# A change to a kernel

A Trainium2 kernel in raw Bass. Each change is traced through the code before it is run; then its result is given, and at the end why.

## The inputs

From the reference program:

~~~python
D_MODEL = 1024
BATCH = 1
SEQ = 256
DEPTH = 2
HEAD_DIM = 64
NSA_HEADS = 8
NSA_GROUPS = 2
CMP_BLOCK = 32
CMP_STRIDE = 16
CMP_HIDDEN = 256
SEL_BLOCK = 64
SEL_TOPK = 8
NSA_WINDOW = 512
SWA_HEADS = 8
SWA_GROUPS = 2
SWA_WINDOW = 128
FOX_HEADS = 8
FOX_GATE_BIAS = 3.0
Q_BLOCK = 128
REL_BUCKETS = 32
REL_MAX_DIST = 128
D_FF = 2816
N_BRANCH = 3
LN_EPS = 1e-5
DN_ALPHA = (2 * DEPTH) ** 0.25
DN_BETA = (8 * DEPTH) ** -0.25
W_A = NSA_HEADS * HEAD_DIM
KV_A = NSA_GROUPS * HEAD_DIM
W_B = SWA_HEADS * HEAD_DIM
KV_B = SWA_GROUPS * HEAD_DIM
W_C = FOX_HEADS * HEAD_DIM
D_IN = W_A + 6 * KV_A + 3 * NSA_HEADS + W_B + 2 * KV_B + 3 * W_C + FOX_HEADS
N_MIXERS = 2
SSD_D_INNER = 2 * D_MODEL
SSD_HEAD_DIM = 64
SSD_N_HEADS = SSD_D_INNER // SSD_HEAD_DIM
SSD_N_GROUPS = 4
SSD_HEADS_PER_GROUP = SSD_N_HEADS // SSD_N_GROUPS
SSD_D_STATE = 128
SSD_D_CONV = 4
SSD_CHUNK = 128
SSD_CONV_DIM = SSD_D_INNER + 2 * SSD_N_GROUPS * SSD_D_STATE
ATT_HEAD_DIM = 64
ROPE_THETA = 500000.0
def setup_inputs(seed=0):
    out = dict(first_inputs(seed))
    for name, value in second_inputs(seed + 1).items():
        if name != "x":
            out[name + "_2"] = value
    return out
def setup_inputs(seed=0):
    import zlib
    import numpy as np
    out = dict(_drawn_inputs(seed))
    spreads = {}
    factors = {'cmp_pe_k': 28.302,
     'cmp_pe_v': 5.167,
     'swa_sinks': 7.675,
     'fox_b_f': 39.64,
     'b_gate': 51.826,
     'ssd_conv_b_2': 3.151,
     'ssd_d_2': 30.103,
     'ssd_norm_w_2': 5.033,
     'moe_b_router_group_2': 18.366,
     'moe_b_router_expert_2': 6.492}
    for name, (base, spread) in spreads.items():
        noise = np.random.default_rng([zlib.crc32(name.encode()), seed]).standard_normal(out[name].shape)
        drawn = base * np.exp(spread * noise) if base else spread * noise
        out[name] = jnp.asarray(drawn.astype(out[name].dtype))
    for name, factor in factors.items():
        out[name] = (out[name] * factor).astype(out[name].dtype)
    return out
~~~

## The kernel

This version passes the check below. Parts that the changes do not touch are left out, as marked.

~~~python
from contextlib import ExitStack
import numpy as np
import concourse.bass as bass
from concourse import mybir
F32 = mybir.dt.float32
F32R = mybir.dt.float32r
I32 = mybir.dt.int32
ALU = mybir.AluOpType
ACT = mybir.ActivationFunctionType
AX = mybir.AxisListType.X
P = 128
D = 1024
S = 256
KT = D // P
# ... lines 15 to 29 left out
BODY = 4
UNITS = 4
UNIT = SLOT // 2
# ... lines 33 to 37 left out
    def __init__(self, sem, credit=0):
        self.sem = sem
        self.base = credit
        self.issued = credit
    def one(self):
        self.issued += 1
        return 1
    def at(self, n):
        return self.base + n
class Chain:
    def __init__(self, sem):
        self.sem = sem
# ... lines 50 to 62 left out
        self.issued = RING
# ... lines 64 to 83 left out
        self.issued = max(self.issued, upto)
# ... lines 85 to 118 left out
class Core:
    def __init__(self, nc, ctx, a, out):
# ... lines 121 to 129 left out
        self.xT = sb("xT", [P, KT, S])
        self.norm = sb("norm_params", [P, 2, D])
        self.E = sb("bias_tiles", [P, 17 * 384])
# ... lines 133 to 137 left out
        self.taken = 0
        self.etaken = 0
        self.ps = ctx.enter_context(nc.psum_tensor("ps", [P, 8, 512], F32))
        self.scratch = nc.dram_tensor("bias_scratch", [16, 512], F32, kind="Internal").ap()
        self.slots_dram = nc.dram_tensor("slots_scratch", [DEPTH, EXPERTS, S], F32, kind="Internal").ap()
        self.over = ctx.enter_context(nc.sbuf_tensor("slots_overrun", [1, 1], I32))
        self.lent = 0
        self.open_arena()
        ctx.callback(self.close_arena)
        self.gates_dram = nc.dram_tensor("gates_scratch", [DEPTH, EXPERTS, S], F32, kind="Internal").ap()
# ... lines 148 to 154 stand in the diff
        self.h_full = self.counted("hidden_full", credit=4)
        self.stat = self.counted("variance_ready")
        self.std = self.counted("std_ready")
        self.x_hi = self.counted("x_upper_parts_ready")
        self.x_split = self.counted("x_parts_ready")
# ... lines 160 to 182 left out
        self.aux_pe = self.counted("aux_tensor_steps")
        self.aux_act = self.counted("aux_scalar_steps")
        self.aux_dve = self.counted("aux_vector_steps")
        self.stored = self.counted("stores_landed")
# ... lines 187 to 194 left out
    def open_arena(self):
        self.arena_scope = ExitStack()
        self.arena = self.arena_scope.enter_context(self.nc.sbuf_tensor(f"arena_{self.lent}", [P, 14600], F32))
        self.taken = 0
# ... lines 199 to 201 left out
    def counted(self, name, credit=0):
        s = Signal(self.ctx.enter_context(self.nc.semaphore(name)), credit)
        self.counts.append(s)
        return s
    def next_stage(self):
        for s in self.counts:
            s.base = s.issued
    def take(self, n):
        v = self.arena[:, self.taken:self.taken + n]
        self.taken += n
        assert self.taken <= 14600, self.taken
        return v
    def etake(self, n):
        v = self.E[:, self.etaken:self.etaken + n]
# ... lines 216 to 218 left out
def window(view, offset, dims):
    return bass.AP(view.tensor, view.offset + offset, [view.ap[0]] + dims)
def setup_stage(c):
    nc, a, ps = c.nc, c.a, c.ps
    c.taken = 0
    rb = c.take(16)
# ... lines 225 to 233 stand in the diff
        @block.sync
        def _(sp):
            sp.dma_start(c.x[:, :, :], a["x"][0].rearrange("(t p) n -> p t n", p=P)).then_inc(c.small.sem, 16)
            sp.dma_start(c.ident[:, :], a["c_ident"]).then_inc(c.small.sem, 16)
# ... lines 238 to 244 stand in the diff
            s.issue(sp, RING + AHEAD)
        @block.scalar
# ... lines 247 to 268 stand in the diff
            dve.memset(c.zeros[:, :], 0.0)
            dve.memset(c.tiny[:, 2:3], 0.0).then_inc(s.used, RING)
            dve.memset(c.tiny[:, 3:4], 0.0).then_inc(c.h_full.sem, 4)
            dve.memset(c.tiny[:, 8:9], 0.0).then_inc(c.units_done.sem, UNITS)
            dve.memset(c.tiny[:, 4:8], 0.0).then_inc(c.setup_dve.sem, 1)
            dve.wait_ge(c.setup_pe.sem, 1)
            dve.tensor_tensor(brow[0:16, :], ps[0:16, 7, :], bmask[0:16, :], ALU.add).then_inc(c.setup_dve.sem, 1)
            dve.wait_ge(c.setup_pe.sem, 2)
            for t in range(TT):
# ... lines 278 to 287 stand in the diff
    def __init__(self, c, chunks, source):
        self.chunks = chunks
        self.source = source
        self.loops = chunks // BODY
# ... lines 292 to 296 left out
def issue_mlp(s, sp, mlp):
    p0 = mlp.pos
    s.issue(sp, p0 + RING)
    if mlp.loops > 1:
        with sp.Fori(1, mlp.loops) as i:
            for q in range(RING):
                sp.wait_ge(s.used, i * RING + (p0 + q - RING + 1))
                into, src = mlp.source(q, i)
# ... lines 305 to 311 stand in the diff
            return scope.enter_context(c.nc.sbuf_tensor(f"{name}_{c.lent}", shape, dtype))
        w_parts = [[sb(f"weight_{part}_{b}", [P, UNIT]) for part in ("upper", "lower")] for b in range(UNITS)]
        x_parts = [sb(f"x_{part}", [P, KT, S]) for part in ("upper", "lower")]
# ... lines 315 to 324 stand in the diff
    TURN = 2 * BODY
    def units(n):
        order = ((0, 0), (1, 0), (0, 1), (1, 1), (2, 0), (2, 1))
        return [(3 * n + q, half, (6 * n + u) % UNITS) for u, (q, half) in enumerate(order)]
# ... lines 329 to 331 left out
    def part(b, which, slot):
        v = w_parts[b][which][:, :]
        return v if slot % 3 == 2 else cols8(v)
    def bodies(eng, emit):
        if mlp.loops:
            with eng.Fori(0, mlp.loops) as i:
                for n in range(BODY):
                    emit(i, n)
        for n in range(mlp.tail):
            emit(mlp.loops, n)
# ... lines 342 to 347 stand in the diff
            for b in range(4):
                z = pe.matmul(ps[:, b, :], c.zeros[0:1, 0:P], c.zeros[0:1, :], start=True, stop=False)
                if b == 0 and mlp.pad:
                    z.then_inc(s.used, mlp.pad)
            def chunk(i, n):
                for u, (slot, half, b) in enumerate(units(n)):
                    pe.wait_ge(c.w_split.sem, i * 6 * BODY + c.w_split.at(6 * n + u + 1))
                    w = [part(b, which, slot) for which in range(2)]
                    if u < 4:
# ... lines 357 to 359 left out
                        for k in range(KT):
                            for of_w, of_x in PARTS:
                                mm = pe.matmul(ps[:, 4 + m % 4, u % 2 * S:(u % 2 + 1) * S], w[of_w][:, k, :],
                                               x_parts[of_x][:, k, :], start=(k == 0 and (of_w, of_x) == PARTS[0]),
                                               stop=(k == KT - 1 and (of_w, of_x) == PARTS[-1]))
                    else:
                        pe.wait_ge(c.h_full.sem, i * TURN + c.h_full.at(2 * n + half + 1))
                        for t in range(TT):
                            for cols in range(2):
                                for of_w, of_h in PARTS:
# ... lines 370 to 387 stand in the diff
            def chunk(i, n):
                for u, (slot, half, b) in enumerate(units(n)):
                    if half == 0:
                        act.wait_ge(s.landed[slot], i * 16 + slots0[slot])
                    act.wait_ge(c.units_done.sem, i * 6 * BODY + c.units_done.at(6 * n + u - UNITS + 1))
                    act.activation(part(b, 0, slot), source(slot, half), ACT.Copy).then_inc(c.w_hi.sem, 1)
                for j in range(2):
                    m = 2 * n + j
# ... lines 396 to 401 stand in the diff
            def chunk(i, n):
                for u, (slot, half, b) in enumerate(units(n)):
                    dve.wait_ge(c.w_hi.sem, i * 6 * BODY + c.w_hi.at(6 * n + u + 1))
                    dve.tensor_tensor(part(b, 1, slot), source(slot, half), part(b, 0, slot).bitcast(F32),
                                      ALU.subtract).then_inc(c.w_split.sem, 1)
                for j in range(2):
# ... lines 408 to 410 left out
                    upper = dve.tensor_tensor(h_parts[0][:, j, :], up, sg[m % 2][:, :], ALU.mult)
                    if j == 0:
                        upper.then_inc(s.used, 3)
                    dve.tensor_tensor(hid[m % 2][:, :], up, sg[m % 2][:, :], ALU.mult).then_inc(c.h_hi.sem, 1)
# ... lines 415 to 427 stand in the diff
        act.dma_start(c.norm[:, 0, :], gamma.partition_broadcast(P)).then_inc(c.norm_loaded.sem, 16)
        act.dma_start(c.norm[:, 1, :], beta.partition_broadcast(P)).then_inc(c.norm_loaded.sem, 16)
        c.norm_loaded.issued += 32
    return load
def norm_stage(c, weight, last=False):
    nc, ps, s = c.nc, c.ps, c.stream
    c.taken = 0
# ... lines 435 to 437 left out
    with nc.Block() as block:
        @block.sync
        def _(sp):
            if last:
                for t in range(TT):
                    sp.wait_ge(c.x_new.sem, c.x_new.at(t + 1))
                    sp.dma_start(c.out[0, t * P:(t + 1) * P, :], c.x[:, t, :]).then_inc(c.stored.sem, 16)
                sp.wait_ge(c.stored.sem, c.stored.at(32))
        @block.vector
        def _(dve):
# ... lines 448 to 457 left out
            for t in range(TT):
                dve.wait_ge(c.std.sem, c.std.at(t + 1))
                ch.link(dve, dve.reciprocal(rstd[:, t, 0:1], rstd[:, t, 1:2]))
                ch.link(dve, dve.tensor_scalar(c.x[:, t, :], c.x[:, t, :], mv[:, t, 0:1], rstd[:, t, 0:1], ALU.subtract, ALU.mult))
# ... lines 462 to 466 left out
        def _(act):
            for t in range(TT):
                act.wait_ge(c.stat.sem, c.stat.at(t + 1))
                act.activation(rstd[:, t, 1:2], rstd[:, t, 0:1], ACT.Sqrt).then_inc(c.std.sem, c.std.one())
            if not last:
                for t in range(TT):
                    act.wait_ge(c.xT_ps.sem, c.xT_ps.at(t + 1))
                    act.activation(c.xT[:, :, t * P:(t + 1) * P],
                                   ps[:, 4 + 2 * t:6 + 2 * t, :].rearrange("p b (k n) -> p (b k) n", k=4), ACT.Copy)
        @block.tensor
        def _(pe):
            if not last:
                for t in range(TT):
                    pe.wait_ge(c.x_new.sem, c.x_new.at(t + 1))
                    for k in range(KT):
                        m = pe.transpose(ps[:, 4 + 2 * t + k // 4, (k % 4) * P:(k % 4 + 1) * P],
                                         c.x[:, t, k * P:(k + 1) * P], c.ident[:, :])
                    m.then_inc(c.xT_ps.sem, c.xT_ps.one())
# ... lines 485 to 488 left out
    def __init__(self, products, copy, engine, needs=(), frees=0):
        self.products = products
        self.copy = copy
# ... lines 492 to 494 left out
def run_projections(c, groups, pe=None, act=None, dve=None, banks=(4, 5, 6, 7), owed=0):
# ... lines 496 to 500 left out
    for g, grp in enumerate(groups):
# ... lines 502 to 518 left out
        if grp.engine == "act" and act is not None:
            act.wait_ge(c.proj_full.sem, c.proj_full.at(g + 1))
            grp.copy(act, bank).then_inc(c.by_act.sem, c.by_act.one())
        if grp.engine == "dve" and dve is not None:
            dve.wait_ge(c.proj_full.sem, c.proj_full.at(g + 1))
            grp.copy(dve, bank).then_inc(c.by_dve.sem, c.by_dve.one())
# ... lines 525 to 528 left out
def copier(dst, src):
    def copy(eng, bank):
        if eng.engine == mybir.EngineType.Activation:
            return eng.activation(dst, src(bank), ACT.Copy)
        return eng.tensor_copy(dst, src(bank))
# ... lines 534 to 539 left out
    def __init__(self, q, k, nk, bias, values, extra=None, sink=None):
# ... lines 541 to 544 left out
        self.values = values
        self.extra = extra
        self.sink = sink
def attention_stage(c, units, raw, nm, lsum, before=None):
    nc, ps, s = c.nc, c.ps, c.stream
# ... lines 550 to 645 left out
def transpose_mix(c, rows, outT, n):
# ... lines 647 to 655 left out
    def scalar(act):
        for g in range(n // 2):
            act.wait_ge(c.mixT_ps.sem, c.mixT_ps.at(g + 1))
            act.activation(outT[:, 2 * g:2 * g + 2, :], c.ps[:, 4 + g % 4, :].rearrange("p (f n) -> p f n", f=2),
                           ACT.Copy).then_inc(c.mixT.sem, c.mixT.one())
# ... lines 661 to 696 left out
    c.taken = 0
# ... lines 698 to 721 left out
def mix_projection_stage(c, plan, b, l):
# ... lines 723 to 729 left out
    def kv_tile(pos, ik, iv):
# ... lines 731 to 733 left out
        vals = Group(lambda bank: [[(bank[:, t * P:(t + 1) * P], c.xT[:, k, t * P:(t + 1) * P], w[:, k, P:2 * P])
# ... lines 735 to 737 left out
    def compress_input():
        w = cols8(s.slot(plan.cmp))
        return Group(lambda bank: [[(bank[64 * par:64 * par + 64, q * P:(q + 1) * P], w[:, k, q * HD:(q + 1) * HD],
                                     c.xT[:, k, par:S:2]) for k in range(KT)] for q in range(4) for par in range(2)],
                     copier(b["z2"], lambda bank: bank), "dve", (plan.cmp,), 1)
    def value_rows(pos, i):
        w = cols8(s.slot(pos))
        return Group(lambda bank: [[(bank[:, t * S:(t + 1) * S], c.xT[:, k, t * P:(t + 1) * P], w[:, k, :])
# ... lines 746 to 749 left out
    gf = Group(lambda bank: [[(bank[:, t * 32:(t + 1) * 32], c.xT[:, k, t * P:(t + 1) * P], wgf[:, k, 0:32])
# ... lines 751 to 758 left out
    with nc.Block() as block:
        @block.sync
        def _(sp):
            s.issue(sp, plan.cw1[0][0] + AHEAD)
        @block.tensor
        def _(pe):
            _, owed = run_projections(c, groups, pe=pe)
            settle(c, pe, owed)
        @block.scalar
        def _(act):
            for dst, src in ((b["pe"], a["c_pe"][l]), (b["bf"], a["fox_b_f"][l].partition_broadcast(P)),
                             (b["sinks"], a["swa_sinks"][l].partition_broadcast(P)), (b["bgate"], a["c_bgate"][l])):
                act.dma_start(dst, src).then_inc(c.small.sem, 16)
# ... lines 772 to 777 stand in the diff
def mix_small_stage(c, plan, b):
    nc, s, ps = c.nc, c.stream, c.ps
    z2, hidT = b["z2"], b["hidT"]
    with nc.Block() as block:
        @block.sync
        def _(sp):
            s.issue(sp, plan.proj_end + AHEAD)
        @block.tensor
        def _(pe):
            pe.wait_ge(c.small.sem, c.small.at(0))
            for v in range(2):
# ... lines 789 to 799 left out
                mm.then_inc(c.aux_pe.sem, c.aux_pe.one())
            pe.wait_ge(c.aux_dve.sem, c.aux_dve.at(3))
# ... lines 802 to 805 left out
            mm.then_inc(c.aux_pe.sem, c.aux_pe.one())
            s.ready(pe, plan.cw2)
            w2 = s.slot(plan.cw2).rearrange("p (v j n) -> p v j n", v=16, j=2)
            pe.wait_ge(c.aux_act.sem, c.aux_act.at(3))
# ... lines 810 to 817 left out
            pe.drain().then_inc(c.aux_pe.sem, c.aux_pe.one())
            pe.drain().then_inc(s.used, 1)
        @block.scalar
        def _(act):
            ch = c.act_chain
            act.wait_ge(c.aux_dve.sem, c.aux_dve.at(1))
            ch.link(act, act.activation(b["lt"][:, 1, :, :], b["lt"][:, 1, :, :], ACT.Exp, scale=-1.0))
            act.activation(b["lt"][:, 1, :, :], b["lt"][:, 1, :, :], ACT.Ln, bias=c.ones[:, 0:1]).then_inc(c.aux_act.sem, c.aux_act.one())
            for v in range(2):
                act.wait_ge(c.aux_pe.sem, c.aux_pe.at(v + 1))
# ... lines 828 to 833 left out
                ins.then_inc(c.aux_act.sem, c.aux_act.one())
# ... lines 835 to 837 left out
        def _(dve):
            ch = c.dve_chain
            dve.wait_ge(c.small.sem, c.small.at(0))
# ... lines 841 to 843 left out
            dve.scalar_tensor_tensor(b["lt"][:, 1, :, :], b["lt"][:, 0, :, :], -1.0, b["lt"][:, 0, :, :], ALU.mult, ALU.max).then_inc(c.aux_dve.sem, c.aux_dve.one())
            ch.link(dve, dve.tensor_scalar(b["sinks"], b["sinks"], -1.0, None, ALU.mult))
            dve.memset(c.tiny[:, 8:9], 0.0).then_inc(c.aux_dve.sem, c.aux_dve.one())
            dve.wait_ge(c.aux_act.sem, c.aux_act.at(1))
            dve.scalar_tensor_tensor(b["lf"], b["lt"][:, 0, :, :], 0.0, b["lt"][:, 1, :, :], ALU.min, ALU.subtract
                                     ).then_inc(c.aux_dve.sem, c.aux_dve.one())
            dve.wait_ge(c.aux_pe.sem, c.aux_pe.at(3))
            for k, sign in enumerate((1.0, -1.0)):
                dve.tensor_scalar(b["cT"][0:8, k, :], ps[0:8, 6, 0:S], sign / SCALE, None, ALU.mult)
            dve.wait_ge(c.aux_pe.sem, c.aux_pe.at(4))
# ... lines 854 to 887 left out
def mix_combine_stage(c, b):
# ... lines 889 to 893 left out
    with nc.Block() as block:
        @block.vector
        def _(dve):
            ch = c.dve_chain
            dve.tensor_tensor(es, nm[:, 24:32, :], spread(b["sinks"], 2), ALU.subtract).then_inc(c.aux_dve.sem, c.aux_dve.one())
            dve.wait_ge(c.aux_act.sem, c.aux_act.at(1))
# ... lines 900 to 919 left out
        def _(act):
            act.wait_ge(c.aux_dve.sem, c.aux_dve.at(1))
            act.activation(es, es, ACT.Exp).then_inc(c.aux_act.sem, c.aux_act.one())
            scalar(act)
        @block.tensor
        def _(pe):
            pe.wait_ge(c.mix.sem, c.mix.at(1))
            tensor(pe)
# ... lines 928 to 930 left out
    nc, s, ps = c.nc, c.stream, c.ps
# ... lines 932 to 936 left out
        def _(sp):
            s.issue(sp, plan.end + AHEAD)
# ... lines 939 to 975 left out
        def _(act):
            load_norm(act)
            for g in range(24):
                act.wait_ge(c.proj_full.sem, c.proj_full.at(g + 1))
                if g >= 2:
                    act.wait_ge(c.merged.sem, c.merged.at(g - 1))
                act.activation(sgm[g % 2], ps[:, 4 + g % 4, 0:S], ACT.Sigmoid, bias=b["bgate"][:, g:g + 1]
                               ).then_inc(c.gate_act.sem, c.gate_act.one())
        @block.vector
        def _(dve):
            ch = c.dve_chain
            for g in range(24):
                br, f = g // 8, g % 8
                dve.wait_ge(c.gate_act.sem, c.gate_act.at(g + 1))
                out = ps[:, 4 + g % 4, S:2 * S]
                if br == 0:
                    dve.tensor_tensor(mT[:, f, :], out, sgm[g % 2], ALU.mult).then_inc(c.merged.sem, c.merged.one())
                else:
                    tmp = tmps[g % 2]
                    dve.wait_ge(c.merged.sem, c.merged.at(g - 1))
                    ch.link(dve, dve.tensor_tensor(tmp, out, sgm[g % 2], ALU.mult))
                    dve.tensor_tensor(mT[:, f, :], mT[:, f, :], tmp, ALU.add).then_inc(c.merged.sem, c.merged.one())
# ... lines 998 to 1015 left out
def ssd_mixer(c, plan, load_norm):
    nc, s, ps, a = c.nc, c.stream, c.ps, c.a
    c.taken = 0
# ... lines 1019 to 1040 left out
    def z_group(i):
        w = cols8(s.slot(plan.z[i]))
        def copy(eng, bank):
            return eng.activation(zT[:, 2 * i:2 * i + 2, :], bank.rearrange("p (j n) -> p j n", j=2), ACT.Silu)
        return Group(lambda bank: [[(bank[:, j * S:(j + 1) * S], w[:, k, j * P:(j + 1) * P], c.xT[:, k, :])
                                    for k in range(KT)] for j in range(2)], copy, "act", (plan.z[i],), 1)
    with nc.Block() as block:
        @block.sync
        def _(sp):
            for dst, src in ((cols[:, 0:152], a["c_ssd"]), (dtb, a["ssd_dt_bias_2"][0].partition_broadcast(P)),
                             (alog, a["ssd_a_log_2"][0].partition_broadcast(P))):
                sp.dma_start(dst, src).then_inc(c.small.sem, 16)
            s.issue(sp, plan.proj_end + AHEAD)
# ... lines 1054 to 1097 left out
        def _(act):
            for g in range(8):
                act.wait_ge(c.proj_full.sem, c.proj_full.at(g + 1))
                act.activation(zT[:, 2 * g:2 * g + 2, :], ps[:, 4 + g % 4, :].rearrange("p (j n) -> p j n", j=2),
                               ACT.Silu).then_inc(c.by_act.sem, c.by_act.one())
            for i in range(24):
                act.wait_ge(c.by_dve.sem, c.by_dve.at(i + 1))
                act.activation(xbc[:, i, :], conv[i % 2], ACT.Silu).then_inc(c.aux_act.sem, c.aux_act.one())
        @block.vector
        def _(dve):
            ch = c.dve_chain
            dve.wait_ge(c.small.sem, c.small.at(48))
            for i in range(24):
                dve.wait_ge(c.proj_full.sem, c.proj_full.at(8 + i + 1))
                if i >= 2:
                    dve.wait_ge(c.aux_act.sem, c.aux_act.at(i - 1))
# ... lines 1114 to 1126 left out
    with nc.Block() as block:
        @block.scalar
        def _(act):
            ch = c.act_chain
            act.wait_ge(c.aux_dve.sem, c.aux_dve.at(1))
            ch.link(act, act.activation(dt1, dt1, ACT.Exp, scale=-1.0))
            act.activation(alog, alog, ACT.Exp).then_inc(c.aux_act.sem, c.aux_act.one())
            act.activation(dt1, dt1, ACT.Ln, bias=c.ones[:, 0:1]).then_inc(c.aux_act.sem, c.aux_act.one())
        @block.vector
        def _(dve):
            ch = c.dve_chain
            dve.scalar_tensor_tensor(dt1, dt, -1.0, dt, ALU.mult, ALU.max).then_inc(c.aux_dve.sem, c.aux_dve.one())
            dve.wait_ge(c.aux_act.sem, c.aux_act.at(2))
            ch.link(dve, dve.scalar_tensor_tensor(dt, dt, 0.0, dt1, ALU.max, ALU.add))
            dve.scalar_tensor_tensor(da, dt, -1.0, bass.AP(alog.tensor, alog.offset, [alog.ap[0], [0, 2], [1, 32]]),
                                     ALU.mult, ALU.mult).then_inc(c.aux_dve.sem, c.aux_dve.one())
# ... lines 1143 to 1148 left out
            for g in range(PG):
                dve.wait_ge(c.aux_pe.sem, c.aux_pe.at(g + 1))
                dve.tensor_tensor(cb[:, g, 0:S], ps[:, 4 + g % 4, 0:S], c.tri[:, 0, :], ALU.mult)
                dve.tensor_tensor(cb[:, g, S:384], ps[:, 4 + g % 4, S:384], c.tri[:, 1, P:S], ALU.mult).then_inc(c.by_dve.sem, c.by_dve.one())
            dve.wait_ge(c.aux_pe.sem, c.aux_pe.at(5))
# ... lines 1154 to 1157 left out
        def _(pe):
# ... lines 1159 to 1165 left out
            for g in range(PG):
                pe.matmul(ps[:, 4 + g, 0:S], xbc[:, 16 + g, 0:P], xbc[:, 20 + g, :], start=True, stop=True)
                pe.matmul(ps[:, 4 + g, S:384], xbc[:, 16 + g, P:S], xbc[:, 20 + g, P:S], start=True, stop=True
                          ).then_inc(c.aux_pe.sem, c.aux_pe.one())
            pe.wait_ge(c.aux_dve.sem, c.aux_dve.at(2))
# ... lines 1171 to 1176 left out
            m.then_inc(c.aux_pe.sem, c.aux_pe.one())
# ... lines 1178 to 1222 left out
        def _(act):
            for h in range(NH):
                act.wait_ge(c.s_ready.sem, c.s_ready.at(h + 1))
                if h >= 2:
                    act.wait_ge(c.p_ready.sem, c.p_ready.at(h - 1))
                act.activation(dec[h % 2], diff[h % 2], ACT.Exp).then_inc(c.pt_ready.sem, c.pt_ready.one())
    c.next_stage()
    with nc.Block() as block:
        @block.sync
        def _(sp):
            s.issue(sp, plan.end + AHEAD)
        @block.scalar
        def _(act):
            load_norm(act)
            for i in range(16):
                act.activation(xbc[:, i, :], zT[:, i, :], ACT.Square).then_inc(c.aux_act.sem, c.aux_act.one())
            for g in range(PG):
                act.wait_ge(c.stat.sem, c.stat.at(g + 1))
                act.activation(diff[0][:, 0:S], diff[1][:, 0:S], ACT.Sqrt).then_inc(c.std.sem, c.std.one())
        @block.tensor
        def _(pe):
            for g in range(PG):
                for i in range(4):
                    pe.wait_ge(c.aux_act.sem, c.aux_act.at(4 * g + i + 1))
                    m = pe.matmul(ps[:, 4 + g, 0:S], c.ones[:, :], xbc[:, 4 * g + i, :], start=(i == 0), stop=(i == 3))
                m.then_inc(c.aux_pe.sem, c.aux_pe.one())
# ... lines 1249 to 1260 left out
        def _(dve):
            ch = c.dve_chain
            for g in range(PG):
                dve.wait_ge(c.aux_pe.sem, c.aux_pe.at(g + 1))
                if g:
                    dve.wait_ge(c.std.sem, c.std.at(g))
                dve.tensor_scalar(diff[1][:, 0:S], ps[:, 4 + g, 0:S], 1.0 / 512, 1e-5, ALU.mult, ALU.add).then_inc(c.stat.sem, c.stat.one())
                dve.wait_ge(c.std.sem, c.std.at(g + 1))
                ch.link(dve, dve.reciprocal(rstd, diff[0][:, 0:S]))
                for i in range(4):
                    k = 4 * g + i
                    ins = dve.scalar_tensor_tensor(zT[:, k, :], zT[:, k, :], norm_w[:, k:k + 1], rstd, ALU.mult, ALU.mult)
                ins.then_inc(c.mix.sem, c.mix.one())
# ... lines 1274 to 1286 left out
        self.mlp = Mlp(c, 2 * EXPERTS, source)
        self.end = len(s.loads)
def router_stage(c, plan, l):
    nc, s, ps, a = c.nc, c.stream, c.ps, c.a
    c.taken = EXPERTS * S
# ... lines 1292 to 1309 left out
    with nc.Block() as block:
        @block.sync
        def _(sp):
            sp.dma_start(bias[:, 0:4], a["moe_b_router_group_2"][l].partition_broadcast(P)).then_inc(c.small.sem, 16)
            sp.dma_start(bias[:, 4:36], a["moe_b_router_expert_2"][l].partition_broadcast(P)).then_inc(c.small.sem, 16)
            sp.dma_start(first, a["c_first"]).then_inc(c.small.sem, 16)
            sp.dma_start(iota, a["c_iota"]).then_inc(c.small.sem, 16)
            s.issue(sp, plan.router_end + AHEAD)
            sp.wait_ge(c.aux_dve.sem, c.aux_dve.at(7))
            sp.dma_start(c.gates_dram[l], gT[0:32, :]).then_inc(c.stored.sem, 16)
            sp.dma_start(c.slots_dram[l], sT[0:32, :]).then_inc(c.stored.sem, 16)
            sp.wait_ge(c.stored.sem, c.stored.at(32))
        @block.tensor
        def _(pe):
# ... lines 1324 to 1329 left out
            m.then_inc(c.aux_pe.sem, c.aux_pe.one())
            settle(c, pe, 1)
            pe.wait_ge(c.aux_dve.sem, c.aux_dve.at(2))
# ... lines 1333 to 1336 left out
            m.then_inc(c.aux_pe.sem, c.aux_pe.one())
            pe.wait_ge(c.aux_dve.sem, c.aux_dve.at(5))
# ... lines 1339 to 1341 left out
            pe.transpose(ps[0:1, 7, 0:P], most[:, 0:1], c.ident[:, :]).then_inc(c.aux_pe.sem, c.aux_pe.one())
        @block.scalar
        def _(act):
            act.wait_ge(c.aux_dve.sem, c.aux_dve.at(1))
            act.activation(eg, eg, ACT.Exp).then_inc(c.aux_act.sem, c.aux_act.one())
            act.wait_ge(c.aux_dve.sem, c.aux_dve.at(3))
            act.activation(sc[:, 5, :], sc[:, 5, :], ACT.Exp).then_inc(c.aux_act.sem, c.aux_act.one())
        @block.vector
        def _(dve):
# ... lines 1351 to 1359 left out
            dve.wait_ge(c.small.sem, c.small.at(64))
            dve.wait_ge(c.aux_pe.sem, c.aux_pe.at(1))
# ... lines 1362 to 1365 left out
            dve.tensor_tensor(eg, lg[:, :, 0:4], over(sc[:, 0, :], 1, 4), ALU.subtract).then_inc(c.aux_dve.sem, c.aux_dve.one())
# ... lines 1367 to 1371 left out
            dve.wait_ge(c.aux_act.sem, c.aux_act.at(1))
# ... lines 1373 to 1377 left out
            dve.tensor_tensor(mask, o1, o2, ALU.add).then_inc(c.aux_dve.sem, c.aux_dve.one())
            dve.tensor_tensor(sc[:, 5, :], sc[:, 0, :], sc[:, 3, :], ALU.subtract).then_inc(c.aux_dve.sem, c.aux_dve.one())
            dve.wait_ge(c.aux_act.sem, c.aux_act.at(2))
# ... lines 1381 to 1384 left out
            dve.tensor_tensor(w32, o1, over(sc[:, 6, :], 1, 32), ALU.mult).then_inc(c.aux_dve.sem, c.aux_dve.one())
            dve.wait_ge(c.aux_pe.sem, c.aux_pe.at(2))
# ... lines 1387 to 1390 left out
            dve.tensor_reduce(most[:, 0:1], slots[:, :, 0:32], mybir.AxisListType.XY, ALU.max).then_inc(c.aux_dve.sem, c.aux_dve.one())
            dve.wait_ge(c.aux_pe.sem, c.aux_pe.at(3))
            do(dve.tensor_copy(gT[0:32, :], ps[0:32, 5, 0:S]))
            do(dve.tensor_reduce(most[0:1, 2:3], ps[0:1, 7, 0:P], AX, ALU.max))
            dve.tensor_copy(sT[0:32, :], ps[0:32, 5, S:2 * S]).then_inc(c.aux_dve.sem, c.aux_dve.one())
            dve.tensor_scalar(c.over[0:1, 0:1], most[0:1, 2:3], float(SLOTS), None, ALU.is_ge).then_inc(c.aux_dve.sem, c.aux_dve.one())
# ... lines 1397 to 1399 left out
    c.taken = kept
    return slots, iota
def experts_stage(c, mlp, l, load_norm, slots, iota):
    nc, ps, s = c.nc, c.ps, c.stream
# ... lines 1404 to 1419 left out
    c.taken = start
    gates_all = c.arena[:, 0:EXPERTS * S]
    hid = [c.take(2 * S).rearrange("p (k n) -> p k n", k=2) for _ in range(BODY)]
    sg = [c.take(S) for _ in range(2)]
# ... lines 1424 to 1431 left out
    def open_accumulators(pe):
        for b in range(4):
            z = pe.matmul(ps[:, b, :], c.zeros[0:1, 0:P], c.zeros[0:1, :], start=True, stop=False)
            if b == 0 and mlp.pad:
                z.then_inc(s.used, mlp.pad)
# ... lines 1437 to 1440 left out
    with nc.Block() as block:
        @block.sync
        def _(sp):
            issue_mlp(s, sp, mlp)
# ... lines 1445 to 1547 left out
        def _(act):
# ... lines 1549 to 1552 left out
            def packed():
# ... lines 1554 to 1558 left out
                def tokens_out(count):
                    act.wait_ge(K.gathered, count)
                    act.activation(xe, ps[:, 4:6, :].rearrange("p b (k n) -> p (b k) n", k=4), ACT.Copy).then_inc(K.xe_full, 1)
                tokens_out(1)
                with act.Fori(0, TURNS) as i:
# ... lines 1564 to 1567 left out
                    act.activation(hT, ps[:, 6, :].rearrange("p (j n) -> p j n", j=4), ACT.Copy).then_inc(K.hT_full, 1)
                    tokens_out(i + 2)
                    act.wait_ge(s.used, i * RING + (p0 + RING))
                    act.activation(y[:, 512:D], ps[:, 6, :], ACT.Copy).then_inc(K.y_full[1], 1)
            def dense():
# ... lines 1573 to 1575 left out
                with act.Fori(0, TURNS) as i:
                    for m in range(2 * BODY):
                        act.wait_ge(DN.hid_full, i * 2 * BODY + m + 1)
                        act.wait_ge(DN.h_full, i * 2 * BODY + m + 3)
                        act.activation(sg[m % 2], ps[:, 4 + m % 4, 0:S], ACT.Silu).then_inc(DN.sg_full, 1)
            branch(act, packed, dense)
        @block.vector
        def _(dve):
            def packed():
# ... lines 1585 to 1596 left out
                with dve.Fori(0, TURNS) as i:
# ... lines 1598 to 1602 left out
                    dve.scalar_tensor_tensor(back, slots_sp[:, bass.ds(i * S, S)], iota[:, SLOTS:SLOTS + 1],
                                             gates_sp[:, bass.ds(i * S, S)], ALU.is_equal, ALU.mult).then_inc(K.weights, 1)
                    dve.wait_ge(K.y0_ps, i + 1)
                    dve.tensor_copy(y[:, 0:512], ps[:, 7, :]).then_inc(K.y_full[0], 1)
            def dense():
                dve.memset(sg[0], 0.0).then_inc(DN.h_full, 4)
                dve.wait_ge(c.spread_landed.sem, 64 * (l + 1))
                with dve.Fori(0, TURNS) as i:
                    for n in range(BODY):
                        for j in range(2):
# ... lines 1613 to 1618 left out
                            dve.tensor_tensor(hid[n][:, j, :], upg[m % 2], sg[m % 2], ALU.mult).then_inc(DN.h_full, 1)
# ... lines 1620 to 1629 left out
def dilated_mixer(c, plan, load_norm):
    nc, s, ps, a = c.nc, c.stream, c.ps, c.a
    c.taken = 0
# ... lines 1633 to 1668 left out
    with nc.Block() as block:
        @block.sync
        def _(sp):
            for dst, src in ((masks, a["c_dilated"]), (rotm, a["c_rot"]), (pos_i, a["positions_2"][0].partition_broadcast(P))):
                sp.dma_start(dst, src).then_inc(c.small.sem, 16)
            s.issue(sp, plan.proj_end + AHEAD)
        @block.tensor
        def _(pe):
            _, owed = run_projections(c, groups, pe=pe)
            settle(c, pe, owed)
        @block.scalar
        def _(act):
            run_projections(c, groups, act=act)
            act.wait_ge(c.aux_dve.sem, c.aux_dve.at(2))
            act.activation(sinT, sinT, ACT.Sin)
            act.activation(cosT, cosT, ACT.Sin)
        @block.vector
        def _(dve):
            ch = c.dve_chain
            dve.wait_ge(c.small.sem, c.small.at(48))
            ch.link(dve, dve.tensor_copy(ang, pos_i))
            ch.link(dve, dve.tensor_scalar(ang, ang, c.tiny[:, 1:2], None, ALU.mult))
            for out, shift in ((sinT, 0.0), (cosT, 0.25)):
# ... lines 1692 to 1698 left out
                dve.tensor_scalar(out, red, -3.1415925, None, ALU.max).then_inc(c.aux_dve.sem, c.aux_dve.one())
    c.small.issued += 48
    c.next_stage()
    with nc.Block() as block:
        @block.tensor
        def _(pe):
            for i in range(24):
                if i >= 4:
                    pe.wait_ge(c.by_dve.sem, c.by_dve.at(i - 3))
                pe.matmul(ps[:, 4 + i % 4, 0:S], rotm, qk[:, i, :], start=True, stop=True).then_inc(c.aux_pe.sem, c.aux_pe.one())
        @block.vector
        def _(dve):
            ch = c.dve_chain
            for i in range(24):
                dve.wait_ge(c.aux_pe.sem, c.aux_pe.at(i + 1))
                ins = dve.tensor_tensor(rot[:, (i % 2) * S:(i % 2 + 1) * S], ps[:, 4 + i % 4, 0:S], sinT, ALU.mult)
                ins.then_inc(c.by_dve.sem, c.by_dve.one())
                ch.link(dve, dve.tensor_tensor(qk[:, i, :], qk[:, i, :], cosT, ALU.mult))
                dve.tensor_tensor(qk[:, i, :], qk[:, i, :], rot[:, (i % 2) * S:(i % 2 + 1) * S], ALU.add)
# ... lines 1718 to 1725 left out
    c.taken = base_taken
    attention_stage(c, units, raw, nm, lsum)
    c.taken = base_taken
# ... lines 1729 to 1736 left out
    with nc.Block() as block:
        @block.sync
        def _(sp):
            s.issue(sp, plan.end + AHEAD)
        @block.vector
        def _(dve):
# ... lines 1743 to 1749 left out
            ins.then_inc(c.aux_dve.sem, c.aux_dve.one())
            dve.wait_ge(c.aux_act.sem, c.aux_act.at(1))
# ... lines 1752 to 1766 left out
        def _(act):
            load_norm(act)
            act.wait_ge(c.aux_dve.sem, c.aux_dve.at(1))
            act.activation(w, w, ACT.Exp).then_inc(c.aux_act.sem, c.aux_act.one())
            scalar(act)
        @block.tensor
        def _(pe):
            pe.wait_ge(c.mix.sem, c.mix.at(1))
            tensor(pe)
            pe.wait_ge(c.mixT.sem, c.mixT.at(2))
            for r in range(2):
                s.ready(pe, plan.out[r])
                wo = rows2(s.slot(plan.out[r]))
                for kk in range(2):
                    k = 2 * r + kk
                    for t in range(TT):
                        for half in range(2):
                            m = pe.matmul(ps[:, 2 * t + half, :], outT[:, k, t * P:(t + 1) * P],
                                          wo[:, kk, half * 512:(half + 1) * 512], start=(k == 0), stop=(k == 3))
                m.then_inc(s.used, 1)
    c.next_stage()
def ffn_plan(c, w1, w2):
    def source(q, i):
        c0 = (i * BODY + q // 3) * CHUNK
        if q % 3 == 2:
            return rows2, w2[bass.ds(c0, CHUNK), :].rearrange("(k p) n -> p k n", p=P)
        return cols8, w1[:, bass.ds(c0 + D_FF * (q % 3), CHUNK)].rearrange("(k p) n -> p k n", p=P)
    return Mlp(c, D_FF // CHUNK, source)
def build(nc, a, out, until=None):
    with ExitStack() as ctx:
# ... lines 1797 to 1799 left out
            plans.append((ffn_plan(c, a["ffn1_w1"][l], a["ffn1_w2"][l]), MixPlan(c, l),
                          ffn_plan(c, a["ffn2_w1"][l], a["ffn2_w2"][l])))
        ssd, moe0 = SsdPlan(c), MoePlan(c, 0)
        dil, moe1 = DilatedPlan(c), MoePlan(c, 1)
# ... lines 1804 to 1810 stand in the diff
            token_mix(c, mix, l, norm_loader(c, a["ln2_g"][l], a["ln2_b"][l]))
            norm_stage(c, 1.0)
            if until == ("mix", l):
                return c
            c.taken = 0
            mlp_stage(c, ffn2, norm_loader(c, a["ln3_g"][l], a["ln3_b"][l]))
# ... lines 1817 to 1819 left out
        ssd_mixer(c, ssd, norm_loader(c, a["ln_g_2"][0, 0], a["ln_b_2"][0, 0]))
# ... lines 1821 to 1824 left out
        experts_stage(c, moe0.mlp, 0, norm_loader(c, a["ln_g_2"][0, 1], a["ln_b_2"][0, 1]), slots, iota)
# ... lines 1826 to 1828 left out
        dilated_mixer(c, dil, norm_loader(c, a["ln_g_2"][1, 0], a["ln_b_2"][1, 0]))
# ... lines 1830 to 1833 left out
        experts_stage(c, moe1.mlp, 1, norm_loader(c, a["ln_g_2"][1, 1], a["ln_b_2"][1, 1]), slots, iota)
        norm_stage(c, 1.0, last=True)
        return c
def t5_bucket(dist):
    n = np.maximum(dist, 0)
    ratio = np.log(np.maximum(n, 1).astype(np.float32) / np.float32(16)) / np.float32(np.log(128 / 16))
    large = 16 + (ratio * 16).astype(np.int32)
    return np.where(n < 16, n, np.minimum(large, 31))
def constants():
# ... lines 1843 to 1849 stand in the diff
    k["c_onehot"] = onehot * (dist >= 0)
    bmask = np.zeros((16, 512), f)
    bmask[:, dist < 0] = NEG
    bmask[8:, dist >= 128] = NEG
    k["c_bmask"] = bmask
    tok = np.arange(S)
    k["c_tri"] = (tok[:, None] <= tok[None]).astype(f).reshape(TT, P, S).transpose(1, 0, 2).copy()
    d = 128 + np.arange(P)[:, None] - np.arange(384)[None]
    k["c_causal"] = np.where(d >= 0, 0, NEG).astype(f)
    k["c_dilated"] = np.stack([np.where((d >= 0) & (d % r == 0) & (d <= 128 * r), 0, NEG) for r in (1, 4, 16)], 1).astype(f)
    rot = np.zeros((P, P), f)
# ... lines 1861 to 1865 left out
    inv = (f(500000.0) ** (-np.arange(0, 16, 2, dtype=f) / f(16))).astype(f)
    p = np.arange(P) % 64
    k["c_cols"] = np.stack([(np.arange(P) >= 31).astype(f), np.where(p < 16, inv[p % 8], 0).astype(f)], 1)
    k["c_iota"] = np.concatenate([np.tile(np.arange(SLOTS, dtype=f), (P, 1)), (np.arange(P) % SLOTS)[:, None].astype(f)], 1)
    first = np.concatenate([8 - np.arange(4), 64 - np.arange(32)]).astype(f)
    k["c_first"] = np.tile(first, (P, 1))
    return k
_DIRECT = ["x", "rel_bias", "ln1_g", "ln1_b", "ffn1_w1", "ffn1_w2", "w_in", "cmp_k_w1", "cmp_k_w2", "cmp_v_w1",
# ... lines 1874 to 1878 left out
def lay_out(inputs):
    arrays = {n: np.ascontiguousarray(inputs[n]) for n in _DIRECT}
    pe = [np.asarray(inputs[n]).reshape(DEPTH, 16, P).transpose(0, 2, 1) for n in ("cmp_pe_k", "cmp_pe_v")]
    arrays["c_pe"] = np.ascontiguousarray(np.concatenate(pe, 2))
    arrays["c_bgate"] = np.ascontiguousarray(np.asarray(inputs["b_gate"]).reshape(DEPTH, 24, P).transpose(0, 2, 1))
    cw = np.asarray(inputs["ssd_conv_w_2"])[0].reshape(4, 24, P).transpose(2, 1, 0).reshape(P, 96)
    cbias = np.asarray(inputs["ssd_conv_b_2"])[0].reshape(24, P).T
    nw = np.asarray(inputs["ssd_norm_w_2"])[0].reshape(16, P).T
# ... lines 1887 to 1900 left out
~~~

## The check

Each version is built for the chip and then run in the instruction-level simulator with its race detector on. The run must end, and the outputs must be finite and agree with the reference within bounds. A version can fail by a data race, a semaphore race, a deadlock, NaN or inf, wrong values, a read of memory that it has not written, or a refusal by the build. The simulator fills memory that was never written with NaN and refuses most reads of bytes that still belong to an earlier tile.

## Change 1, to the kernel above

~~~diff
--- before.py
+++ after.py
@@ -148,7 +148,7 @@
         self.small = self.counted("small_loads_landed")
         self.setup_dve = self.counted("setup_vector_done")
         self.setup_pe = self.counted("setup_tensor_done")
-        self.setup_act = self.counted("setup_scalar_done")
+        self.bias_landed = self.counted("bias_tiles_landed")
         self.norm_loaded = self.counted("norm_params_landed")
         self.hid_full = self.counted("hidden_products_full")
         self.sg_full = self.counted("silu_full")
@@ -225,9 +225,6 @@
     onehot = c.take(512)
     bmask = c.take(512)
     brow = c.take(512)
-    flip = c.take(P)
-    hank = c.take(16 * 384)
-    hank_v = hank.rearrange("p (h n) -> p h n", h=16)
     E_v = c.E[:, :].rearrange("p (h n) -> p h n", h=17)
     s = c.stream
     with nc.Block() as block:
@@ -238,7 +235,6 @@
             sp.dma_start(rb[0:32, :], a["rel_bias"]).then_inc(c.small.sem, 16)
             sp.dma_start(onehot[0:32, :], a["c_onehot"]).then_inc(c.small.sem, 16)
             sp.dma_start(bmask[0:16, :], a["c_bmask"]).then_inc(c.small.sem, 16)
-            sp.dma_start(flip, a["c_flip"]).then_inc(c.small.sem, 16)
             sp.dma_start(E_v[:, 16, :], a["c_causal"]).then_inc(c.small.sem, 16)
             sp.dma_start(c.tri[:, :, :], a["c_tri"]).then_inc(c.small.sem, 16)
             sp.dma_start(c.tiny[:, 0:2], a["c_cols"]).then_inc(c.small.sem, 16)
@@ -247,22 +243,15 @@
         def _(act):
             act.wait_ge(c.setup_dve.sem, 2)
             act.dma_start(c.scratch, brow[0:16, :]).then_inc(c.stored.sem, 16)
-            act.wait_ge(c.stored.sem, 16)
-            act.dma_start(hank_v, bass.AP(c.scratch.tensor, 0, [[1, P], [512, 16], [1, 384]])).then_inc(c.setup_act.sem, 16)
         @block.tensor
         def _(pe):
-            pe.wait_ge(c.small.sem, 16 * 9)
+            pe.wait_ge(c.small.sem, 16 * 8)
             pe.matmul(ps[0:16, 7, :], rb[0:32, :], onehot[0:32, :], start=True, stop=True).then_inc(c.setup_pe.sem, 1)
             for t in range(TT):
                 for k in range(KT):
                     m = pe.transpose(ps[:, 2 * t + k // 4, (k % 4) * P:(k % 4 + 1) * P],
                                      c.x[:, t, k * P:(k + 1) * P], c.ident[:, :])
             m.then_inc(c.setup_pe.sem, 1)
-            pe.wait_ge(c.setup_act.sem, 16)
-            for h in range(16):
-                if h >= 4:
-                    pe.wait_ge(c.setup_dve.sem, 3 + h - 4 + 1)
-                pe.matmul(ps[:, 4 + h % 4, 0:384], flip, hank_v[:, h, :], start=True, stop=True).then_inc(c.setup_pe.sem, 1)
         @block.vector
         def _(dve):
             dve.memset(c.ones[:, :], 1.0)
@@ -278,10 +267,7 @@
                 m = dve.tensor_copy(c.xT[:, :, t * P:(t + 1) * P],
                                     ps[:, 2 * t:2 * t + 2, :].rearrange("p b (k n) -> p (b k) n", k=4))
             m.then_inc(c.setup_dve.sem, 1)
-            for h in range(16):
-                dve.wait_ge(c.setup_pe.sem, 2 + h + 1)
-                dve.tensor_copy(E_v[:, h, :], ps[:, 4 + h % 4, 0:384]).then_inc(c.setup_dve.sem, 1)
-    c.small.issued += 144
+    c.small.issued += 128
     c.stored.issued += 16
     c.next_stage()
 class Mlp:
@@ -305,7 +291,11 @@
                 sp.dma_start(into(s.slot(q)), src).then_inc(s.landed[q], 16)
     s.issued = max(s.issued, p0 + RING * mlp.loops)
     s.issue(sp, p0 + 3 * mlp.chunks + AHEAD)
-def mlp_stage(c, mlp, load_norm):
+def load_bias_tiles(c, sp):
+    E_v = c.E[:, :].rearrange("p (h n) -> p h n", h=17)
+    sp.wait_ge(c.stored.sem, 16)
+    sp.dma_start(E_v[:, 0:16, :], bass.AP(c.scratch.tensor, P - 1, [[-1, P], [512, 16], [1, 384]])).then_inc(c.bias_landed.sem, 16)
+def mlp_stage(c, mlp, load_norm, load_first=None):
     c.close_arena()
     with ExitStack() as scope:
         def sb(name, shape, dtype=F32R):
@@ -315,10 +305,10 @@
         h_parts = [sb(f"hidden_{part}", [P, 2, S]) for part in ("upper", "lower")]
         hid = [sb(f"hidden_{b}", [P, S], F32) for b in range(2)]
         sg = [sb(f"silu_{b}", [P, S], F32) for b in range(2)]
-        mlp_programs(c, mlp, load_norm, w_parts, x_parts, h_parts, hid, sg)
+        mlp_programs(c, mlp, load_norm, load_first, w_parts, x_parts, h_parts, hid, sg)
     c.open_arena()
 PARTS = ((0, 0), (1, 0), (0, 1))
-def mlp_programs(c, mlp, load_norm, w_parts, x_parts, h_parts, hid, sg):
+def mlp_programs(c, mlp, load_norm, load_first, w_parts, x_parts, h_parts, hid, sg):
     nc, ps, s = c.nc, c.ps, c.stream
     p0 = mlp.pos
     slots0 = [s.value[p0 + q] for q in range(RING)]
@@ -342,6 +332,8 @@
     with nc.Block() as block:
         @block.sync
         def _(sp):
+            if load_first:
+                load_first(c, sp)
             issue_mlp(s, sp, mlp)
         @block.tensor
         def _(pe):
@@ -370,18 +362,10 @@
                                     mm = pe.matmul(ps[:, 2 * t + cols, :], h_parts[of_h][:, half, t * P:(t + 1) * P],
                                                    w[of_w][:, cols * 512:(cols + 1) * 512], start=False, stop=False)
                     mm.then_inc(c.units_done.sem, 1)
-            pe.wait_ge(c.x_split.sem, c.x_split.at(2))
+            pe.wait_ge(c.x_split.sem, c.x_split.at(4))
             bodies(pe, chunk)
             for b in range(4):
                 pe.matmul(ps[:, b, 0:1], c.zeros[0:1, 0:P], c.zeros[0:1, 0:1], start=False, stop=True)
-        @block.gpsimd
-        def _(pool):
-            for half in range(2):
-                k = slice(4 * half, 4 * half + 4)
-                pool.tensor_copy(x_parts[0][:, k, :], c.xT[:, k, :]).then_inc(c.x_hi.sem, 1)
-                pool.wait_ge(c.x_hi.sem, c.x_hi.at(half + 1))
-                pool.tensor_tensor(x_parts[1][:, k, :], c.xT[:, k, :], x_parts[0][:, k, :].bitcast(F32),
-                                   ALU.subtract).then_inc(c.x_split.sem, 1)
         @block.scalar
         def _(act):
             load_norm(act)
@@ -396,6 +380,9 @@
                     act.wait_ge(c.units_done.sem, i * 6 * BODY + c.units_done.at(6 * n + 2 * j + 2))
                     act.wait_ge(c.h_full.sem, i * TURN + c.h_full.at(m - 1))
                     act.activation(sg[m % 2][:, :], ps[:, 4 + m % 4, 0:S], ACT.Silu).then_inc(c.sg_full.sem, 1)
+            for part_k in range(4):
+                k = slice(2 * part_k, 2 * part_k + 2)
+                act.activation(x_parts[0][:, k, :], c.xT[:, k, :], ACT.Copy).then_inc(c.x_hi.sem, 1)
             bodies(act, chunk)
         @block.vector
         def _(dve):
@@ -415,13 +402,18 @@
                     dve.wait_ge(c.h_hi.sem, i * TURN + c.h_hi.at(m + 1))
                     dve.tensor_tensor(h_parts[1][:, j, :], hid[m % 2][:, :], h_parts[0][:, j, :].bitcast(F32),
                                       ALU.subtract).then_inc(c.h_full.sem, 1)
+            for part_k in range(4):
+                k = slice(2 * part_k, 2 * part_k + 2)
+                dve.wait_ge(c.x_hi.sem, c.x_hi.at(part_k + 1))
+                dve.tensor_tensor(x_parts[1][:, k, :], c.xT[:, k, :], x_parts[0][:, k, :].bitcast(F32),
+                                  ALU.subtract).then_inc(c.x_split.sem, 1)
             bodies(dve, chunk)
     for sig in (c.sg_full, c.h_full, c.h_hi):
         sig.issued += 2 * mlp.chunks
     for sig in (c.w_hi, c.w_split, c.units_done):
         sig.issued += 6 * mlp.chunks
-    c.x_hi.issued += 2
-    c.x_split.issued += 2
+    c.x_hi.issued += 4
+    c.x_split.issued += 4
     c.next_stage()
 def norm_loader(c, gamma, beta):
     def load(act):
@@ -772,6 +764,7 @@
             run_projections(c, groups, act=act)
         @block.vector
         def _(dve):
+            dve.wait_ge(c.bias_landed.sem, 16)
             run_projections(c, groups, dve=dve)
     c.small.issued += 64
     c.next_stage()
@@ -1804,7 +1797,7 @@
         setup_stage(c)
         for l, (ffn1, mix, ffn2) in enumerate(plans):
             c.taken = 0
-            mlp_stage(c, ffn1, norm_loader(c, a["ln1_g"][l], a["ln1_b"][l]))
+            mlp_stage(c, ffn1, norm_loader(c, a["ln1_g"][l], a["ln1_b"][l]), load_bias_tiles if l == 0 else None)
             norm_stage(c, 0.5)
             if until == ("ffn1", l):
                 return c
@@ -1843,7 +1836,6 @@
     f = np.float32
     k = {}
     k["c_ident"] = np.eye(P, dtype=f)
-    k["c_flip"] = np.eye(P, dtype=f)[::-1].copy()
     dist = 255 - np.arange(512)
     onehot = np.zeros((32, 512), f)
     onehot[t5_bucket(dist), np.arange(512)] = 1
~~~

### Trace

1. The hunks in order.
   - `setup_act` is replaced by `bias_landed` in the counted signals.
   - `flip` and `hank` leave the setup arena. `rb`, `onehot`, `bmask` and `brow` stay.
   - The `c_flip` load is dropped.
   - On scalar, the `stored` wait and the `hank` load are dropped. On tensor, the `small` wait becomes `16 * 8` and 16 flip matmuls on banks 4 to 7 go. On vector, 16 copies into `E_v` go. `small.issued` becomes 128.
   - `load_bias_tiles` is new: sync waits `stored` at 16 and loads `E_v[:, 0:16, :]` from `scratch` with a reversed partition step.
   - `mlp_stage` and `mlp_programs` take `load_first`, which runs at the head of the sync program.
   - The tensor wait on `x_split` becomes 4 and the gpsimd block goes.
   - Scalar writes `x_parts[0]` in four pieces, vector writes `x_parts[1]` in four pieces, and both counts grow by 4.
   - The mix projection's vector program waits `bias_landed` at 16.
   - `build` passes the loader at layer 0, and the constant `c_flip` goes.

2. Setup load count. The remaining increments of `small` are x, ident, rb, onehot, bmask, causal, tri and cols: eight loads, 128. The tensor wait of `16 * 8` is the full total, and `issued += 128` matches. `c.next_stage()` then sets the base to 128 for later `at` calls. Closed.

3. Setup counters. `setup_pe` now reaches 2 and vector waits for 1 and 2. `setup_dve` gets 1 from the memset and 1 from `brow`, and scalar waits for 2. The removed waits at `3 + h - 4 + 1` and `2 + h + 1` went with their producers. Nothing waits on a lost increment in the printed lines.

4. Does the reversed load give the same tiles? Before, `hank[p,h,n] = scratch[512h + p + n]`, and the flip put row 127-p at p. Now the offset is `P - 1` with step -1, so `E[p,h,n] = scratch[512h + 127 - p + n]`. At p=0, h=15, n=383 the index is 127+7680+383 = 8190, under 8192. At p=127, h=0, n=0 it is 0. Values and bounds agree. The destination's partitions come from dim 0, as the Trainium skill's SBUF page requires, and the negative step is on the DRAM side, where that rule does not apply. The Trainium skill does not say that a negative DRAM step is refused. Descriptors: 128 × 16 runs over 16 engines is 128 each, far from the limit.

5. Is `scratch` written before it is read? Scalar issues `act.dma_start(c.scratch, brow[0:16, :]).then_inc(c.stored.sem, 16)`, and sync runs `sp.wait_ge(c.stored.sem, 16)` before the new load. `stored` has no other increment before this point in the printed lines, so 16 is the full count of that DMA. That is the completion wait the Trainium skill's DMA page asks for between two dependent DMAs. Closed for the DRAM side.

6. Is `E` complete before its readers? The load increments `bias_landed` by 16. Vector waits for 16 in the mix projection, and attention is a later block. The wait is absolute and `bias_landed` is incremented once, so layer 1 meets it at once. The causal tile at index 16 is disjoint. Closed.

7. New split of x. Scalar writes pieces k = 0-1, 2-3, 4-5, 6-7 and increments `x_hi` to 1, 2, 3, 4. Vector waits `x_hi.at(part_k + 1)`, subtracts, and increments `x_split` to 4. Tensor waits `x_split.at(4)`; that covers both parts, since each lower piece follows its upper piece. On both engines these lines precede `bodies`, and scalar's copies wait on nothing, so no cycle forms: vector waits only on scalar there. The counts grow by 4, so the next MLP's base is 4. Copying to float32r on scalar is the operation already used for `part(b, 0, slot)`, and both operands of the subtract are in SBUF, all partitions from 0. Closed.

8. What went with the removed scalar wait? Previously `act.wait_ge(c.stored.sem, 16)` stood in the setup block. It also proved that the store had finished reading `brow`. After the change no engine in setup waits for that read. The next act is `c.close_arena()` in `mlp_stage`, and `brow` was taken from the arena. Who overwrites its bytes?

9. Addresses. `rb` 16, `onehot` 512, `bmask` 512 words, so `brow` is words 1040 to 1552 of the arena: bytes 4160 to 6208 on partitions 0-15. The MLP buffers: w[:, k, :] spans 8 × 128, so a unit is 1024 words, 4096 B; eight are 32768 B. `x_parts` are 2 × 8192, `h_parts` 2 × 2048, `hid` and `sg` four of 1024. The total is 57344 B against the arena's 58400 B. If the new buffers take the freed arena from its base, upper 0 is bytes 0-4096 and lower 0 is 4096-8192, which contains `brow`. With only 1056 B of slack inside the arena, any packing there covers at least part of `brow`'s 2048 B.

10. Who writes lower 0 first? For n=0, u=0, (slot, half, b) = (0, 0, 0). Scalar waits `s.landed[0]` and `units_done`, the latter met by the credit UNITS, and writes upper 0. Vector then waits `w_hi.at(1)` and writes `part(0, 1, 0)`, which is lower 0. Vector's x pieces before it wait only on scalar's x pieces. None of these waits names `stored`.

11. Does sync's wait order it indirectly? Sync waits `stored` at 16 and only then enters `issue_mlp`. A load issued after that would carry the order through `landed`. But setup already ran `s.issue(sp, RING + AHEAD)`. The ring starts at `self.issued = RING` and `s.used` gets the credit RING, so this issues the first AHEAD loads of the stream, slot 0 among them if AHEAD is at least 1. AHEAD's value is in left-out lines; the call would issue nothing if it were zero. Slot 0's landing therefore carries no dependence on `stored`.

12. Does the end of a block wait for DMAs? The printed code waits explicitly: the router's sync program ends with `sp.wait_ge(c.stored.sem, c.stored.at(32))`, and the mix projection's `small` loads are awaited only in the next block. Weight loads also run on past the block. So the block boundary orders engine work but is not treated as a DMA fence here. The body of the block exit is not printed. If it does not fence, the store's read of `brow` and vector's write of lower 0 are unordered, a write-after-read hazard. It is a matter of ordering, whether or not the store has usually finished by then.

13. Remaining: the removed gpsimd program leaves no wait behind, since its only consumers were the `x_split` wait and its own. Banks 4 to 7 lose the setup matmuls, and bank 7's read into `brow` precedes the block's end.

14. Weighing. The arithmetic, counts and the new load hold. The one fault found is the lost completion wait on the `brow` store before its arena bytes are given to the MLP buffers; sync alone waits for it, and vector's first lower weight part does not follow sync. The forecast is a data race in SBUF, in the first MLP stage. The doubt lies in AHEAD and in the block exit.

Verdict before the run: it fails with a data race (chance of passing: 30 in 100).

### Result

The version was refused by the build.

~~~text
ValueError: I-136: neuron-cc cannot compile the DMA traced at kernel.py:297. Its source access pattern on bias_scratch is [[-1, 128], [512, 16], [1, 384]] ([step, count] in elements, after Bass reshaped it to match the other side), starting at element 127. Dim 0 has a step of -1, and only a later dim may step backwards through DRAM. Issue one DMA for each step of dim 0, or copy in forward order and reorder afterwards (a matmul with a flipped identity reverses the partitions of finite values).
  line 1891, in kernel: r = run_bass_kernel_spmd(nc, [{f"in_{n}": v for n, v in arrays.items()}], core_ids=[0])
~~~

## Trying a fix

The build refuses the new DMA in `load_bias_tiles`. Its source `bass.AP(c.scratch.tensor, P - 1, [[-1, P], [512, 16], [1, 384]])` starts at element 127 and steps dim 0 by -1 over 128 partitions; the message allows a backward step through DRAM only in a later dim. The values are right: partition p needs `scratch[512h + 127 - p + n]`. A repair must keep that mapping without a backward dim 0. One DMA per partition starts each row at `P - 1 - p`, needs no flip matmul, and raises `bias_landed` to 128 × 16 = 2048, so its wait must follow. Step 12's hazard is mended too: the dropped scalar wait on `stored` covered the store's read of `brow`, whose arena bytes the MLP buffers likely take. Scalar must wait before setup ends.

~~~diff
--- before.py
+++ after.py
@@ -244,4 +244,5 @@
             act.wait_ge(c.setup_dve.sem, 2)
             act.dma_start(c.scratch, brow[0:16, :]).then_inc(c.stored.sem, 16)
+            act.wait_ge(c.stored.sem, 16)
         @block.tensor
         def _(pe):
@@ -295,5 +296,6 @@
     E_v = c.E[:, :].rearrange("p (h n) -> p h n", h=17)
     sp.wait_ge(c.stored.sem, 16)
-    sp.dma_start(E_v[:, 0:16, :], bass.AP(c.scratch.tensor, P - 1, [[-1, P], [512, 16], [1, 384]])).then_inc(c.bias_landed.sem, 16)
+    for p in range(P):
+        sp.dma_start(E_v[p:p + 1, 0:16, :], bass.AP(c.scratch.tensor, P - 1 - p, [[512, 1], [512, 16], [1, 384]])).then_inc(c.bias_landed.sem, 16)
 def mlp_stage(c, mlp, load_norm, load_first=None):
     c.close_arena()
@@ -765,5 +767,5 @@
         @block.vector
         def _(dve):
-            dve.wait_ge(c.bias_landed.sem, 16)
+            dve.wait_ge(c.bias_landed.sem, 16 * P)
             run_projections(c, groups, dve=dve)
     c.small.issued += 64
~~~

Every source step is now positive, and the 128 starts from 127 down to 0 give the same tiles. The vector wait of 2048 is the full sum, so no partial count can pass it. The scalar wait orders the store's read of `brow` before the first MLP. New risks are 128 outstanding DMAs, a semaphore value of 2048 and one-partition destinations that may be reshaped. A second hidden fault remains possible, but the counts close, so a pass is likelier. Chance of passing: 80 in 100.

The patched version passed the check.

The pass confirms that 128 loads with forward steps, and a wait of 2048, satisfy the build and the check; the patched version was not run on a chip. The patch cures the refused operand and gives up the single bias load. The added scalar wait also gives up letting the store run past setup. That hunk was not tested alone, and its race was never shown: it rests on left-out lines for buffer placement, AHEAD and the block exit.

## Why change 1 failed

The message supplies the deciding rule: a DRAM source may step backwards in a later dim, not in dim 0. The first dim's sign decides, even where every index is in bounds. Before the change, `hank_v` was loaded with a forward first dim, and the matmuls with `flip` reversed the partitions on the chip, so no DMA needed a backward step.

On a chip. The build refuses this version, so no program exists and nothing reaches a chip.

The trace in hindsight. Step 4 went wrong. It did the index arithmetic correctly, then treated the lack of a refusal known to it as permission. The -1 in the first pair was printed. The removed code was a hint, though no proof: it loaded `hank_v` forward and spent 16 matmuls with `flip` to reverse partitions.

Step 14 repeated the error in saying that the new load holds. It also ranked a race as the first failure, but a refused build precedes any simulated race. Step 3 leaves out a third `setup_dve` increment, `m.then_inc(c.setup_dve.sem, 1)` after the `xT` copies; the wait for 2 is still right.

The possible second fault of steps 8 to 12, the store still reading `brow` when its arena bytes are reused, was never shown by a run. The patched version excludes it: scalar's wait on `stored` stands inside setup, before the arena is closed. No run had the new loads without that wait, so the pass does not tell whether the wait was needed.

To carry over. When a DMA's access pattern has a negative step through DRAM, check which dim carries the sign as well as the range: this build refuses it in dim 0, and as the message puts it only a later dim may step backwards. Correct index arithmetic does not make the operand legal.
